# A change to a kernel

A Trainium2 kernel in raw Bass. Each change is traced through the code before it is run; then its result is given, and at the end why.

## The inputs

From the reference program:

~~~python
D_MODEL = 1024
BATCH = 1
SEQ = 1024
DEPTH = 1
N_META = 16
D_CONV = D_MODEL
CONV_WIDTH = 31
HG_HEADS = 8
HG_DK = 128
HG_DV = D_MODEL // HG_HEADS
D_HK = HG_HEADS * HG_DK
D_HV = HG_HEADS * HG_DV
CHUNK = 64
EPS = 1e-6
SPLIT_SIZES = (D_CONV, D_CONV, D_CONV, D_HK, D_HK, D_HV, D_HV, D_MODEL, D_MODEL)
D_IN = D_CONV * 3 + D_HK * 2 + D_HV * 2 + D_MODEL * 2
_first_inputs = first_inputs
_narrow_inputs = first_inputs
LEFT_CHUNKS = 8
BAND = (LEFT_CHUNKS + 1) * CHUNK
ATT_HEAD_DIM = 64
ATT_HEADS = D_MODEL // 128
ATT_WIDTH = ATT_HEADS * ATT_HEAD_DIM
REL_CLIP = 128
CONV_CH = D_MODEL // 4
CONV_K = 3
SG_WIDTH = D_MODEL // 4
SG_GROUPS = 4
SG_GROUP_DIM = SG_WIDTH // SG_GROUPS
SG_BLOCK = 128
GROUP_DIM = 64
MIX_WIDTH = ATT_WIDTH + CONV_CH + SG_WIDTH
N_GROUPS = MIX_WIDTH // GROUP_DIM
IN_WIDTH = 3 * ATT_WIDTH + 3 * CONV_CH + 2 * SG_WIDTH
D_FF = 4 * D_MODEL
_first_inputs_2 = second_inputs
_narrow_inputs_2 = second_inputs
D_MIX = D_MODEL
OFF_Q = 0
def setup_inputs(seed=0):
    out = dict(first_inputs(seed))
    for name, value in second_inputs(seed + 1).items():
        if name != "x":
            out[name + "_2"] = value
    for name, value in third_inputs(seed + 2).items():
        if name != "x":
            out[name + "_3"] = value
    return out
def setup_inputs(seed=0):
    import zlib
    import numpy as np
    out = dict(_drawn_inputs(seed))
    spreads = {}
    factors = {'rel_bias_2': 2.765}
    for name, (base, spread) in spreads.items():
        noise = np.random.default_rng([zlib.crc32(name.encode()), seed]).standard_normal(out[name].shape)
        drawn = base * np.exp(spread * noise) if base else spread * noise
        out[name] = __import__('jax').numpy.asarray(drawn.astype(out[name].dtype))
    for name, factor in factors.items():
        out[name] = (out[name] * factor).astype(out[name].dtype)
    return out
~~~

## The kernel

This version passes the check below. Parts that the changes do not touch are left out, as marked.

~~~python
from contextlib import ExitStack
import numpy as np
import concourse.bass as bass
from concourse import mybir
F = mybir.dt.float32
FR = mybir.dt.float32r
I32 = mybir.dt.int32
ACT = mybir.ActivationFunctionType
ALU = mybir.AluOpType
AX = mybir.AxisListType.X
ADD, SUB, MUL, MAX, MIN = ALU.add, ALU.subtract, ALU.mult, ALU.max, ALU.min
COPY, SQUARE, EXP, SQRT = ACT.Copy, ACT.Square, ACT.Exp, ACT.Sqrt
# ... lines 13 to 40 left out
for _name, _w in (("ident", 128), ("ones", 128), ("selA8", 64), ("selB8", 1024), ("selA4", 32),
# ... lines 42 to 71 left out
    def tick(self, *key, by=1):
        self.n += by
        assert not self.draft or key not in self.at, key
        self.at[key] = self.n
        return self.sem, by
# ... lines 77 to 87 left out
class Signals:
    def __init__(self, new):
# ... lines 90 to 99 left out
        self.bc, self.row, self.nrm = new("rows_spread"), new("rows_kept"), new("normed")
# ... lines 101 to 110 left out
        self.gt_act, self.gt_dve = new("gates_act"), new("gates_dve")
# ... lines 112 to 155 left out
def chunks(ap, n=8):
    return ap.rearrange("p (c t) -> p c t", c=n)
# ... lines 158 to 162 left out
def program(nc, A, tables, draft):
# ... lines 164 to 244 left out
        row = sb("row", [4, 2, T], F, s)
# ... lines 246 to 274 left out
    ident, ones = C("ident"), C("ones")
# ... lines 276 to 282 left out
    S, TL, PT, OUT = psum[:, 4:6, :], psum[:, 5, 128:256], psum[:, 6, :], psum[:, 7, :]
    LB, OML = lbv[:, 1, :], lbv[:, 2, :]
    i_, f_, a_, u_, w_ = row[:, 0, :], row[:, 1, :], pb[0:4, 0, :], pb[0:4, 1, :], h3[0:4, :]
# ... lines 286 to 344 left out
    def tensor():
# ... lines 346 to 407 left out
        def token_sums(st, acc, off=0, meta=False):
            x = grab(aux, ("tok", st), c.root(st))
            for n in range(8):
                ins = pe.matmul(x[:, n:n + 1], acc[:, off + n * 128:off + (n + 1) * 128], ones[:, 0:1],
                                start=True, stop=True)
            if meta:
                ins = pe.matmul(x[0:META, 8:9], acc[:, 0:META], ones[:, 0:1], start=True, stop=True)
# ... lines 415 to 427 left out
        def half_sums(st, hf, x):
            pe.wait_ge(*c.acc_v(st, "sum", hf))
            for n in range(4):
                a = hf * 512 + n * 128
                pe.matmul(x[:, n:n + 1], sums[:, a:a + 128], ones[:, 0:1], start=True, stop=True)
            pe.wait_ge(*c.acc_v(st, hf))
            for n in range(4):
                a = hf * 512 + n * 128
                ins = pe.matmul(x[:, 4 + n:5 + n], acc7[:, a:a + 128], ones[:, 0:1], start=True, stop=True)
# ... lines 437 to 595 left out
        def rest_out(hf):
            yield from pause(6)
            x = grab(aux, ("tok", "o", hf), c.inv("o2", hf, "mean"))
            for n, st in enumerate(("o1", "o2")):
                pe.wait_ge(*c.acc_v(st, 7, hf))
                for z in range(4):
                    a = hf * 512 + z * 128
                    ins = pe.matmul(x[:, 4 * n + z:4 * n + z + 1], Cb[:, n, a:a + 128], ones[:, 0:1], start=True, stop=True)
# ... lines 604 to 752 left out
        def rest_square(st, hf):
# ... lines 754 to 756 left out
            for n in range(4):
                a = hf * 512 + n * 128
                ins = pe.matmul(x[:, n:n + 1], acc5[:, a:a + 128], ones[:, 0:1], start=True, stop=True)
# ... lines 760 to 820 left out
        def gate_columns():
            x = grab(aux, ("gates",), c.ms_dve("eT"))
            pe.wait_ge(*c.gt_act("em"))
            for n in range(8):
                pe.transpose(x[:, 4 * n:4 * n + 4], u_[:, n * 128:(n + 1) * 128], ident[0:4, 0:4])
                ins = pe.transpose(x[:, 64 + 4 * n:68 + 4 * n], w_[:, n * 128:(n + 1) * 128], ident[0:4, 0:4])
            ins.then_inc(*c.ms_pe.tick("gates"))
        selB4r = selB8[0:4, :, :]
        def mlstm(h):
# ... lines 830 to 838 left out
            pe.wait_ge(*c.gt_dve("nm"))
# ... lines 840 to 972 left out
    def scalar():
# ... lines 974 to 1053 left out
        def hgrn_decay(h):
# ... lines 1055 to 1058 left out
            se.activation(ebl[:, s, 1:9], chunks(f[:, META:TM])[:, :, 127:128].rearrange("p c o -> p (c o)"), EXP)
# ... lines 1060 to 1321 left out
        def spatial():
            for g in range(2):
                yield from pause(2 if g == 0 else 5)
                for m in range(2):
                    se.wait_ge(*c.sp_pe("t", m, g))
                    se.activation(vg[:, 4 * g:4 * g + 4, 128 * m:128 * (m + 1)], chunks(aux.of("sv", m, g), 4),
# ... lines 1328 to 1373 left out
        def gates_in(n, hf):
# ... lines 1375 to 1377 left out
            if n < 2:
                se.activation(vg[:, 4 * hf:4 * hf + 4, 128 * m:128 * (m + 1)], chunks(x, 4),
# ... lines 1380 to 1540 left out
        def first_inputs(n, hf):
# ... lines 1542 to 1549 left out
            else:
                se.activation(v3[:, 0, 4 * hf:4 * hf + 4, 0:128], chunks(x, 4), COPY).then_inc(*c.ev.tick("v3", 0, hf))
# ... lines 1552 to 1557 left out
        def gates_exps():
            se.wait_ge(*c.gt_dve("f"))
# ... lines 1560 to 1565 left out
        def gates_exp():
            se.wait_ge(*c.gt_dve("si"))
            se.activation(f_, f_, EXP).then_inc(*c.gt_act.tick("si"))
            se.wait_ge(*c.gt_dve("em"))
            se.activation(w_, w_, EXP).then_inc(*c.gt_act.tick("em"))
        def mlstm(h):
            s = h % 2
            for g in range(2):
                se.wait_ge(*c.ms_pe("vT", h, g))
                se.activation(v3[:, s, 4 * g:4 * g + 4, 0:128], chunks(aux.of("v3T", h, g), 4),
# ... lines 1576 to 1586 left out
        def head_inputs(h, n):
# ... lines 1588 to 1594 left out
            elif n == 2:
                if h >= 2:
                    se.wait_ge(*c.ms_pe("y", h - 2, 1))
                se.activation(v3[:, s, :, 0:128], chunks(flat(pairs.of(i, 0))), COPY).then_inc(*c.ev.tick("v3", h))
# ... lines 1599 to 1746 left out
    def vector():
        ve = nc.vector
# ... lines 1749 to 1783 left out
        ve.memset(rmask[:, :], 1.0).then_inc(*c.small.tick("ones"))
        ve.wait_ge(*c.small("ones"))
# ... lines 1786 to 1815 left out
        def hgrn_decay(h):
            f = fb[:, h % 2, :]
            bx = chunks(f[:, META:TM])
            ve.wait_ge(*c.hg_dve("scan", h))
            ve.tensor_tensor(chunks(decay[:, META:TM]), bx[:, :, 127:128].to_broadcast([P, 8, 128]), bx, SUB)
# ... lines 1821 to 1830 left out
        def hgrn(h):
# ... lines 1832 to 1835 left out
            def keep(lv):
                m = masks[:, lv:lv + 1, :].to_broadcast([P, 4, 128])
                for g in range(2):
                    dst, src = chunks(Ab[:, g * 512:(g + 1) * 512], 4), chunks(aux.of("A", h, lv, g), 4)
# ... lines 1840 to 2121 left out
        def spatial():
# ... lines 2123 to 2144 left out
            for m in range(2):
                for g in range(2):
# ... lines 2147 to 2150 left out
                    ve.tensor_tensor(chunks(u, 4), chunks(aux.of("mix", m, g), 4),
# ... lines 2152 to 2284 left out
            add_mean_square("n5", m - 1, 0)
        add_mean_square("n5", 7, 0)
        mean_stats("n5", 0)
        for m, tiles in ((4, (0, 1, 2)), (5, (3, 4, 5)), (6, (6, 7)), (7, ())):
            mixed_in(m, 1)
            if m > 4:
                add_mean_square("n5", m - 1, 1)
            for k in tiles:
                mlp_norm(k, 0)
                if k:
                    mlp_low(k - 1, 0)
        add_mean_square("n5", 7, 1)
        mlp_low(7, 0)
        mean_stats("n5", 1)
        for k in range(KT):
            mlp_norm(k, 1)
            if k:
                mlp_low(k - 1, 1)
        mlp_low(7, 1)
        def up(base, u, q, xh, xl, *hf):
            ve.wait_ge(*c.ev("up", base, u, *hf))
            ve.tensor_tensor(q, q, q, MUL).then_inc(*c.ml_dve.tick("sq", base, u, *hf))
            ve.wait_ge(*c.ml_act("hi", base, u, *hf))
            ve.tensor_tensor(xl, q, fp(xh), SUB).then_inc(*c.ml_dve.tick("lo", base, u, *hf))
        def mlp(base, tmp6, xh, xl):
            for u, hf in ((0, 0), (1, 0), (0, 1), (2, 0), (1, 1), (3, 0), (2, 1), (3, 1)):
                up(base, u, up_half(tmp6, u, hf), side_of(xh[:, u, :], hf), side_of(xl[:, u, :], hf), hf)
            for g in range(8):
                for k in range(4):
                    u = 4 * g + k
                    if u > 3:
                        up(base, u, up_buf(tmp6, u), xh[:, k, :], xl[:, k, :])
                for m in range(8 if g < 7 else 2 * HALVED[base]):
                    i, e = down_at(base, g, m // 2), m % 2
                    ve.wait_ge(*c.gemm(i, e))
                    if g == 0 and base == MLP3:
                        ve.wait_ge(*(c.ev("v1", m, 1) if on_pool("ff3", m) else c.ev("v1", m)))
                        ve.scalar_tensor_tensor(X[:, m, :], X[:, m, :], ALPHA, flat(pairs.of(i, e)), MUL,
                                                ADD).then_inc(*c.ev_v.tick("dn", base, g, m))
                    else:
                        ve.tensor_tensor(X[:, m, :], X[:, m, :], flat(pairs.of(i, e)),
                                         ADD).then_inc(*c.ev_v.tick("dn", base, g, m))
        def last_group(m, hf):
            i, x = down_at(MLP2, 7, m // 2, hf), side_of(X[:, m, :], hf)
            ve.wait_ge(*c.gemm(i, m % 2))
            ve.tensor_tensor(x, x, pairs.of(i, m % 2)[:, hf, :], ADD).then_inc(*c.ev_v.tick("dn", MLP2, 7, m, hf))
        def block_norm(k, hf):
            x = side_of(X[:, k, :], hf)
            ve.wait_ge(*c.bc("n6", hf, 0))
            ve.scalar_tensor_tensor(x, x, V("fin_g2", k), aux.of("row", "n6", hf), MUL,
                                    MUL).then_inc(*c.nrm.tick("fin2", k, hf))
        def block_low(k, hf):
            half_low("nx3", k, hf, side_of(X[:, k, :], hf))
        mlp(MLP2, t5, hdh, hdl)
        for hf, tiles in ((0, {}), (1, {2: (0, 1), 3: (2,), 4: (3, 4), 5: (5,), 6: (6, 7)})):
            for m in range(8):
                last_group(m, hf)
                if m > 1:
                    add_mean_square("n6", m - 1, hf)
                if (m, hf) == (0, 1):
                    mean_stats("n6", 0)
                for k in tiles.get(m, ()):
                    block_norm(k, 0)
                    if k:
                        block_low(k - 1, 0)
            add_mean_square("n6", 7, hf)
        block_low(7, 0)
        mean_stats("n6", 1)
        for k in range(KT):
            block_norm(k, 1)
            if k:
                block_low(k - 1, 1)
        block_low(7, 1)
        ve.wait_ge(*c.nrm("fin2", 7, 1))
        ve.memset(pre[:, :, 0:3], 0.0)
        ve.memset(v3[:, :, :, 128:129], 1.0)
        ve.memset(shf, 0.0)
        ve.memset(C3[:, 0, :], 0.0).then_inc(*c.gt_dve.tick("zeros"))
        ve.wait_ge(*c.gt_dve("zeros"))
        def gates_first():
# ... lines 2365 to 2380 stand in the diff
            a8, s8, i8 = chunks(a_), chunks(shf), chunks(i_)
            ve.tensor_copy(s8[:, 1:8, 0:1], a8[:, 0:7, 127:128]).then_inc(*c.gt_dve.tick("shift"))
            ve.wait_ge(*c.gt_dve("shift"))
            ve.tensor_tensor_scan(i_, shf, u_, 0.0, ADD, MAX).then_inc(*c.gt_dve.tick("m"))
            ve.memset(mp[:, 0:1], 0.0).then_inc(*c.gt_dve.tick("mp0"))
            ve.wait_ge(*c.gt_dve("mp0"))
            ve.tensor_tensor(mp[:, 1:8].rearrange("p (c o) -> p c o", o=1), i8[:, 0:7, 127:128], a8[:, 0:7, 127:128],
                             ADD).then_inc(*c.gt_dve.tick("mp"))
            ve.wait_ge(*c.gt_dve("mp"))
            ve.tensor_tensor(chunks(f_), mp[:, :].rearrange("p (c o) -> p c o", o=1).to_broadcast([4, 8, 128]), i8,
                             SUB).then_inc(*c.gt_dve.tick("si"))
            ve.tensor_tensor(w_, a_, i_, ADD).then_inc(*c.gt_dve.tick("am"))
            ve.wait_ge(*c.gt_dve("am"))
            ve.tensor_scalar(w_, w_, -1.0, 87.0, MUL, MIN).then_inc(*c.gt_dve.tick("em"))
            ve.tensor_scalar(i_, i_, -1.0, None, MUL).then_inc(*c.gt_dve.tick("nm"))
        def mlstm(h):
            s = h % 2
            q, o = q3[:, s, :], o3[:, s, :]
            yield
            if h == 0:
                x = aux.of("gates")
                ve.wait_ge(*c.ms_pe("gates"))
                ve.tensor_copy(flat(uT[:, :, :]), x[:, 0:32])
                ve.tensor_copy(flat(eT[:, :, :]), x[:, 64:96]).then_inc(*c.ms_dve.tick("eT"))
                ve.wait_ge(*c.ms_dve("eT"))
            for g in range(2):
                x = aux.of("P", h, g)
                ve.wait_ge(*c.ms_pe("P", h, g))
                if h and g == 0:
                    ve.wait_ge(*c.ms_pe("h", h - 1, 7))
                for n in range(4 * g, 4 * g + 4):
                    ins = ve.scalar_tensor_tensor(Pm[:, n * 128:(n + 1) * 128], x[:, (n % 4) * 128:(n % 4 + 1) * 128],
                                                  uT[:, n, h:h + 1], C("tril_neg"), ADD, ADD)
                ins.then_inc(*c.ms_dve.tick("P", h, 4 * g + 3))
            yield
            yield
            yield
            ve.wait_ge(*c.ms_act("P", h))
            for g in range(2):
                x = aux.of("kd", h, g)
                ve.wait_ge(*c.ms_pe("kT", h, g))
                for n in range(4 * g, 4 * g + 4):
                    ins = ve.tensor_scalar(kd3[:, n * 128:(n + 1) * 128], x[:, (n % 4) * 128:(n % 4 + 1) * 128],
                                           Pm[:, n * 128 + 127:n * 128 + 128], None, MUL)
                ins.then_inc(*c.ms_dve.tick("kd", h, 4 * g + 3))
                yield
            ve.wait_ge(*c.ms_dve("kd", h, 7))
            for g in range(2):
                pm = Pm[:, g * 512:(g + 1) * 512]
                ve.wait_ge(*c.ms_pe("kq", h, g))
                ve.tensor_tensor(pm, aux.of("kq", h, g), pm, MUL).then_inc(*c.ms_dve.tick("w", h, g))
                yield
            for g in range(2):
                x, qg = aux.of("si", h, g), q[:, g * 512:(g + 1) * 512]
                ve.wait_ge(*c.ms_pe("si", h, g))
                ve.tensor_tensor(qg, qg, x, MUL)
                ve.tensor_copy(den[:, 0, 4 * g:4 * g + 4].rearrange("p (c o) -> p c o", o=1),
                               chunks(x, 4)[:, :, 127:128]).then_inc(*c.ms_dve.tick("decay", h, g))
            yield
            ve.wait_ge(*c.ms_dve("decay", h, 1))
            for n in range(7):
                ve.wait_ge(*c.ms_pe("C", h, n))
                if n:
                    ve.wait_ge(*c.ms_dve("C", h, n))
                ve.scalar_tensor_tensor(C3[:, n + 1, :], C3[:, n, :], den[:, 0, n:n + 1],
                                        aux.of("C", h, n)[:, 0:129], MUL, ADD).then_inc(*c.ms_dve.tick("C", h, n + 1))
                if n < 6:
                    yield
            for n in range(8):
                x, dn, hn = aux.of("h", h, n), den[:, 1, n:n + 1], h3[:, n * 128:(n + 1) * 128]
                ve.wait_ge(*c.ms_pe("h", h, n))
                ve.tensor_scalar(dn, x[:, 128:129], -1.0, None, MUL).then_inc(*c.ms_dve.tick("minus", h, n))
                ve.wait_ge(*c.ms_dve("minus", h, n))
                ve.tensor_tensor(dn, x[:, 128:129], dn, MAX).then_inc(*c.ms_dve.tick("abs", h, n))
                ve.wait_ge(*c.ms_dve("abs", h, n))
                ve.tensor_tensor(dn, dn, eT[:, n, h:h + 1], MAX).then_inc(*c.ms_dve.tick("den", h, n))
                ve.wait_ge(*c.ms_dve("den", h, n))
                ve.reciprocal(dn, dn).then_inc(*c.ms_dve.tick("inv", h, n))
                ve.wait_ge(*c.ms_dve("inv", h, n))
                if h and n == 0:
# ... lines 2461 to 2673 left out
            ve.tensor_tensor(x, x, aux.of("row", "m2", hf), SUB).then_inc(*c.nrm.tick("m2", k, hf))
# ... lines 2675 to 3081 left out
def slabs(I):
# ... lines 3083 to 3110 left out
    g = np.zeros((1024, 128), np.float32)
# ... lines 3112 to 3120 left out
def consts():
    cst = np.zeros((128, NCONST), np.float32)
# ... lines 3123 to 3126 left out
    put("ones", np.ones((128, 128), np.float32))
    a = np.zeros((128, 8, 8), np.float32)
    b = np.zeros((8, 8, 128), np.float32)
# ... lines 3130 to 3134 left out
    a = np.zeros((128, 4, 8), np.float32)
    b = np.zeros((8, 4, 128), np.float32)
# ... lines 3137 to 3150 left out
def vectors(I):
    v = np.zeros((128, NVEC), np.float32)
# ... lines 3153 to 3216 left out
~~~

## The check

Each version is built for the chip and then run in the instruction-level simulator with its race detector on. The run must end, and the outputs must be finite and agree with the reference within bounds. A version can fail by a data race, a semaphore race, a deadlock, NaN or inf, wrong values, a read of memory that it has not written, or a refusal by the build. The simulator fills memory that was never written with NaN and refuses most reads of bytes that still belong to an earlier tile.

## Change 1, to the kernel above

~~~diff
--- before.py
+++ after.py
@@ -2365,16 +2365,15 @@
             ve.wait_ge(*c.ev("gates", 1))
             ve.tensor_scalar(f_, f_, V("b_f")[0:4, :], None, ADD).then_inc(*c.gt_dve.tick("f"))
             ve.tensor_scalar(i_, i_, V("b_i")[0:4, :], None, ADD).then_inc(*c.gt_dve.tick("i"))
+            ve.memset(w_, 1.0).then_inc(*c.gt_dve.tick("ones"))
+            ve.wait_ge(*c.gt_dve("ones"))
+            ve.memset(chunks(w_)[:, :, 0:1], 0.0).then_inc(*c.gt_dve.tick("starts"))
         def gates():
             ve.wait_ge(*c.gt_act("ln"))
             ve.tensor_scalar(f_, f_, 0.0, None, MIN).then_inc(*c.gt_dve.tick("min"))
             ve.wait_ge(*c.gt_dve("min"))
             ve.tensor_tensor(f_, f_, a_, SUB).then_inc(*c.gt_dve.tick("logf"))
-            ve.wait_ge(*c.gt_dve("zeros"))
-            ve.memset(w_, 1.0).then_inc(*c.gt_dve.tick("ones"))
-            ve.wait_ge(*c.gt_dve("ones"))
-            ve.memset(chunks(w_)[:, :, 0:1], 0.0).then_inc(*c.gt_dve.tick("starts"))
-            ve.wait_ge(*c.gt_dve("starts"))
+            ve.wait_ge(*c.gt_dve("logf"))
             ve.tensor_tensor_scan(a_, w_, f_, 0.0, MUL, ADD).then_inc(*c.gt_dve.tick("a"))
             ve.wait_ge(*c.gt_dve("a"))
             ve.tensor_tensor(u_, i_, a_, SUB).then_inc(*c.gt_dve.tick("u"))
~~~

### Trace

1. Hunk, top part: `gates_first` gains `memset(w_, 1.0)` ticking `"ones"`, a wait on it, and a memset of `chunks(w_)[:, :, 0:1]` ticking `"starts"`. Hunk, lower part: `gates` loses the `"zeros"` wait, both memsets, and the `"ones"` and `"starts"` waits; it gains a wait on `"logf"` before the scan. Memory touched is `w_ = h3[0:4, :]`, with `f_` and `a_` in the scan; the semaphore is `gt_dve`.

2. Operands: `w_` is [4, 1024] in SBUF, and `chunks` gives [4, 8, 128], so the second memset covers [4, 8, 1], the elements 0, 128, ..., 896. Both instructions are copied unchanged on the same engine, so shapes and dtypes do not alter. No space is added.

3. Does moving the ticks break the names? `tick` adds to `n` and stores `at[key]`. Old order: zeros z, f z+1, i z+2, min z+3, logf z+4, ones z+5, starts z+6, a z+7. New order: f z+1, i z+2, ones z+3, starts z+4, min z+5, logf z+6, a z+7. From `"a"` on, the values are equal. No key is ticked twice on `gt_dve`; the other `"ones"` belongs to `c.small`. Emission order matches the Vector queue's order if `gates_first` is called before `gates`, as `"ln"` depending on `"f"` requires.

4. Removed wait `"zeros"`: was it still needed? `ve.memset(C3[:, 0, :], 0.0)` ticks it and the next line is `ve.wait_ge(*c.gt_dve("zeros"))`, ahead of `def gates_first`. That wait stands in the same queue, so the removed one was a repeat.

5. Removed wait `"starts"`: it ordered the second memset before the scan, and, with value z+6, also `logf` at z+4. The Trainium skill's Vector engine page states that the pipeline drain does not make a same-engine read-after-write safe without a semaphore, so a replacement matters. The new `ve.wait_ge(*c.gt_dve("logf"))` asks for z+6. Only six increments after zeros have been issued by then: f, i, ones, starts, min, logf. All six must have completed. So both `w_` and `f_` are settled before `tensor_tensor_scan(a_, w_, f_, 0.0, MUL, ADD)`; `logf`'s read of `a_` is finished too.

6. The two memsets overlap at eight columns per partition. The moved wait on `"ones"` asks z+3 and stands between them, so the zeros land last. The scan sees 0 at each chunk start and 1 elsewhere, as before.

7. Could the Scalar engine's wait on `"f"` be met by another increment? It asks z+1. The Vector queue is strict FIFO, f is the first increment past zeros, and the later ones come from that same queue. `"i"` already followed f there, so the two extra increments add no new kind of ambiguity. `ve.wait_ge(*c.gt_act("ln"))` still precedes the min, so `f_` is not overwritten while the Scalar engine reads it.

8. Is `w_` used by another engine during the interval it now occupies, from `gates_first` to the scan? Scalar `gates_exps` runs there, and its body at 1560 to 1565 is left out. What is printed: the result arrives in `a_`, since `logf` is `f_ - a_`, and `f_` must survive for the min. Nothing printed names `w_` in that body. The printed Scalar use of `w_` is `activation(w_, w_, EXP)` after `gt_dve("em")`, later than the scan. The PE transposes of `w_` wait for `gt_act("em")`, later still.

9. Does other Vector work overwrite `h3` in between? The printed writer is `mlstm`, through `hn`, which follows the gate columns. Any earlier occupant of those bytes would have to end before `ev("gates", 1)`; the allocation of `h3` and the calling order are left out. Other buffers of the phase, `pre`, `v3`, `shf` and `C3`, already have their memsets ahead of `gates_first`, which fits the phase being open by then.

10. Downstream: `w_` is overwritten by `a_ + i_` (`"am"`) after the scan, with waits on `"a"`, `"shift"`, `"mp0"` and `"mp"` between, each of them at or beyond the scan's own tick. No hazard arises. No wait refers to an event made later, so no cycle appears.

11. Weighing: semaphore values stay consistent, every removed wait is covered, and the new `"logf"` wait supplies the needed order. The riskiest new access is the early `memset(w_, 1.0)`, alongside the Scalar work on the gates. Printed uses of `w_` are closed by the `"em"` wait, while the left-out body of `gates_exps` remains a residual doubt. A pass is forecast.

Verdict before the run: it passes the check (chance of passing: 87 in 100).

### Result

The version passed the check. It also gave the right result on a Trainium2 chip.

## Why change 1 passed

A near version failed with a data race:

~~~text
RaceCondition: Single-core race (core 0)
READ(row) without proper synchronization with prior op WRITE(row) which is DVE instruction #1369, but this READ is only synchronized with DVE instructions through #1368.
Prior Instruction I-24676 : DVE TensorTensor wait:S[gates_dve]>=6 out=[dt.float32@row_set+1024:[[2048, 4], [1, 1024]]] in=[dt.float32@row_set+1024:[[2048, 4], [1, 1024]], dt.float32@pb_set:[[2048, 4], [1, 1024]]] op=AluOpType.subtract  update:S[gates_dve]++1
[cut]
~~~

From that version to this one:

~~~diff
--- before.py
+++ after.py
@@ -2374,5 +2374,5 @@
             ve.wait_ge(*c.gt_dve("min"))
             ve.tensor_tensor(f_, f_, a_, SUB).then_inc(*c.gt_dve.tick("logf"))
-            ve.wait_ge(*c.gt_dve("starts"))
+            ve.wait_ge(*c.gt_dve("logf"))
             ve.tensor_tensor_scan(a_, w_, f_, 0.0, MUL, ADD).then_inc(*c.gt_dve.tick("a"))
             ve.wait_ge(*c.gt_dve("a"))
~~~

The risky place is the scan `ve.tensor_tensor_scan(a_, w_, f_, 0.0, MUL, ADD)`, which reads `f_` soon after `ve.tensor_tensor(f_, f_, a_, SUB)` writes it. In the kernel before the change, no printed wait named that write. The waits on `"ones"` and `"starts"` covered it because both were ticked after `"logf"`. Moving both memsets into `gates_first` puts `"starts"` ahead of `"min"` and `"logf"`.

The line `ve.wait_ge(*c.gt_dve("logf"))` restores the order, and it also covers both memsets of `w_`. With `"zeros"` at value z, `"starts"` is now z+4, `"min"` z+5 and `"logf"` z+6.

The near version waited on `"starts"` there. Its message names the prior write as a DVE subtract on `row_set+1024` with `pb_set` as second input, which is `f_` minus `a_`, and reports a later read of `row` synchronized only through #1368 while the write is #1369. The printed `wait:S[gates_dve]>=6` is the wait on `"min"`, so z is 1, `"starts"` is 5 and `"logf"` is 7; a wait for 5 cannot cover the write. The message as printed does not name the reader, but the one line that differs stands directly before the scan, which is the next instruction to read `f_`, and the wait on `"a"` after the scan covers everything later.

The deciding rule is from the Vector engine page: the drain does not make a same-engine read-after-write safe without a semaphore.

The trace in hindsight. Step 5 decided it: it saw that the removed `"starts"` wait had also ordered `"logf"`, counted six increments after zeros, and closed the read of `f_` with the new wait. The near message agrees with the count: with `"zeros"` at 1, `"min"` is 1 + 5 = 6 and `"logf"` is 7. 

Steps 8 and 9 rested on left-out lines: the body of `gates_exps`, the allocation of `h3` and the calling order. The pass settles for the simulator that the early memsets of `w_` meet no racing access, and the chip run gave the right result with them. Step 3's order, `gates_first` before `gates`, was conditional; the wait value 6 in the near version agrees with it.

To carry over. When instructions move earlier on an engine together with their increments, check which other writes a later wait on those increments had covered, and see that the consumer now waits on the last of its own producers.
